# A change to a kernel

A Trainium2 kernel in raw Bass. Each change is traced through the code before it is run; then its result is given, and at the end why.

## The inputs

From the reference program:

~~~python
D_MODEL = 2048
BATCH = 1
SEQ = 256
DEPTH = 1
DEC_BATCH = 8
DEC_SEQ = 1
PAST_LEN = 2048
PAGE_SIZE = 128
D_MIX = D_MODEL
D_CONF = D_MIX // 2
D_LRU = D_MIX - D_CONF
N_CONF_GROUPS = 8
N_LRU_HEADS = 8
LRU_HEAD_DIM = D_LRU // N_LRU_HEADS
CONF_KERNEL = 31
LRU_CONV = 4
LRU_C = 8.0
N_GROUPS = 4
EXPERTS_PER_GROUP = 8
N_EXPERTS = N_GROUPS * EXPERTS_PER_GROUP
TOP_K = 2
D_EXPERT = D_MODEL // 4
D_PLE = 256
EPS = 1e-6
D_IN = 2 * D_CONF + 2 * D_LRU
kernel_name = "hybrid_conformer_rglru_hmoe_step"
~~~

The reference program's inputs, by name, type and shape:

~~~text
x_prompt: float32 [1, 256, 2048]
x_sample: float32 [8, 1, 2048]
state_conf_conv: float32 [1, 8, 30, 1024]
state_lru_conv: float32 [1, 8, 3, 1024]
state_lru_h: float32 [1, 8, 1024]
p_prompt: float32 [1, 1, 256, 256]
p_sample: float32 [1, 8, 1, 256]
norm1_g: float32 [1, 2048]
w_in: float32 [1, 2048, 4096]
b_in: float32 [1, 4096]
conf_dw_w: float32 [1, 31, 1024]
conf_dw_b: float32 [1, 1024]
conf_ln_g: float32 [1, 1024]
conf_ln_b: float32 [1, 1024]
lru_conv_w: float32 [1, 4, 1024]
lru_conv_b: float32 [1, 1024]
lru_wa: float32 [1, 8, 128, 128]
lru_ba: float32 [1, 8, 128]
lru_wx: float32 [1, 8, 128, 128]
lru_bx: float32 [1, 8, 128]
lru_lambda: float32 [1, 1024]
w_out: float32 [1, 2048, 2048]
norm2_g: float32 [1, 2048]
w_grp: float32 [1, 2048, 4]
b_grp: float32 [1, 4]
w_rt: float32 [1, 2048, 32]
b_rt: float32 [1, 32]
w_gate: float32 [1, 32, 2048, 512]
w_up: float32 [1, 32, 2048, 512]
w_down: float32 [1, 32, 512, 2048]
ple_norm_g: float32 [1, 2048]
w_ple: float32 [1, 256, 2048]
w_pg: float32 [1, 2048, 2048]
b_pg: float32 [1, 2048]
final_g: float32 [2048]
~~~

## The kernel

This version passes the check below. Parts that the changes do not touch are left out, as marked.

~~~python
import numpy as np
import concourse.bass as bass
from concourse import mybir
from concourse.alu_op_type import AluOpType as ALU
ACT = mybir.ActivationFunctionType
F32 = mybir.dt.float32
I32 = mybir.dt.int32
U32 = mybir.dt.uint32
AX = mybir.AxisListType.X
D = 2048
SEQ = 256
NB = 8
TOK = SEQ + NB
DC = 1024
CK = 31
LK = 4
E = 32
NG = 4
EG = E // NG
F = D // 4
DP = 256
EPS = 1e-6
P = 128
KD = D // P
TC = DC // P
ROWS = [P, P, NB]
NS = 12
CH_IN = 32
CH_OUT = 16
CH_PLE = 2
CH_FRONT = CH_IN + CH_OUT + CH_PLE
CH_EXP = 12
CH_PG0 = CH_FRONT + E * CH_EXP
WIN = 64
NSLOT = 2 * TOK
XW = NSLOT + WIN
HALF = NSLOT // 2
R_BIG = 37888
YROWS = -(-2 * XW // (2 * P)) * 2 * P
MAX_OVER = NSLOT // WIN
V_CW = 0
V_N1, V_PN, V_BIN, V_BPG, V_DWB, V_LNG, V_LNB = 248, 264, 280, 312, 328, 336, 344
V_LW, V_LB, V_BA, V_BX, V_LAM, V_H0 = 352, 384, 392, 400, 408, 416
NV = 480
GROUP_COL = [0, 256, 512, 768, 2048, 2560, 3072, 3584]
UW = CK - 1 + TOK
LW = LK - 1 + TOK
CT_IN, CT_OUT, CT_PLE, CT_PG = 0, 32, 48, 64
def build(nc, a, o):
    top = [((nc.sbuf_base + 31) // 32) * 32]
    def region(size):
        at = top[0]
        top[0] += size
        assert top[0] <= nc.sbuf_usable_end, (top[0], nc.sbuf_usable_end)
        return at
    def place(name, shape, dt, at):
        return nc.alloc_sbuf_tensor_at(name, shape, dt, offset=at)
    def sem(name):
        return nc.alloc_semaphore(name)
    r_ring = region(NS * 8192)
    r_h = region(3 * 8192)
    r_big = region(R_BIG)
    r_xs = region(3 * 8192)
    r_xt = region(KD * TOK * 4)
    r_const = region(10616)
    ring = place("ring", [P, NS, D], F32, r_ring)
    h = place("h", [P, 3, D], F32, r_h)
    U = place("U", [P, TC, UW], F32, r_big)
    at = r_big + TC * UW * 4
    mix = place("mix", [P, KD, TOK], F32, at)
    stage = place("stage", [P, 2, DC], F32, at)
# ... lines 72 to 74 left out
    at += KD * TOK * 4
    L = place("L", [P, TC, LW], F32, at)
    at += TC * LW * 4
    wr = place("wr", [P, KD, NG + E], F32, at)
    at += KD * (NG + E) * 4
    br = place("br", [P, NG + E], F32, at)
    at += 160
    htail = place("htail", [P, TC, NB + 1], F32, at)
    at += 288
    assert at <= r_big + R_BIG
    sdump2 = place("sdump2", [P, 512], F32, r_big + 4 * 8192)
    ysb = place("ysb", [P, 2, D // 2], F32, r_big)
    g0 = place("g0", [P, 3, D], F32, r_big)
    hg = place("hg", [P, 3, D], F32, r_big)
    fing = place("fing", [P, D], F32, r_big + 3 * 8192)
    xdump = place("xdump", [P, 2, D], F32, r_xs)
    sdump = place("sdump", [P, 512], F32, r_xs + 12288)
    dg = place("dg", [P, 3, P], F32, r_xs + 16896)
    g1 = place("g1", [P, 3, D], F32, r_xs + 16896)
    lxc = place("lxc", [P, TC, TOK], F32, r_xs)
    wa = place("wa", [P, TC, P], F32, r_xs + 8448)
    wx = place("wx", [P, TC, P], F32, r_xs + 8448 + 4096)
    R = place("R", [P, 4, TOK], F32, r_xs + 16640)
    I = place("I", [P, 2, TOK], F32, r_xs + 20864)
    sc_out = place("sc_out", [P, DC], F32, r_xs)
    sl_out = place("sl_out", [P, DC], F32, r_xs + 4096)
    sh_out = place("sh_out", [P, DC], F32, r_xs + 8192)
    pleT = place("pleT", [P, KD, TOK], F32, r_xs)
    xT = place("xT", [P, KD, TOK], F32, r_xt)
    hT = place("hT", [P, 2, TOK], F32, r_xt)
    onehot = place("onehot", [P, 3, XW], F32, r_xt)
    iota = place("iota", [P, XW], F32, r_xt + 7104)
    rxT = place("rxT", [P, 3, TOK], F32, r_xt + 13632)
    prow = place("prow", [P, 3, DP], F32, r_xt + 8448)
    pT = place("pT", [P, 2, TOK], F32, r_xt + 11520)
    xwin = place("xwin", [P, KD, WIN], F32, r_xt + 7104)
    hid = place("hid", [P, 4, WIN], F32, r_xt + 11200)
    sgl = place("sgl", [P, F], F32, r_xt + 12224)
    at = r_const
    ident = place("ident", [P, P], F32, at)
    ones = place("ones", [P, P], F32, at + 512)
    vT = place("vT", [P, NV], F32, at + 1024)
    T = place("T", [P, 4, TOK], F32, at + 2944)
    pconv = place("pconv", [P, TC, NB], F32, at + 2944)
    sqp = place("sqp", [P, 3, 4], F32, r_const + 10560)
    g2n = place("g2n", [P, KD], F32, r_const + 10496)
    zeros = place("zeros", [P, 512], F32, at + 3200)
    sq = place("sq", [P, 2, TOK], F32, at + 7168)
    plru = place("plru", [P, TC, NB], F32, at + 7168)
    sg = place("sg", [P, TOK], F32, at + 9280)
    g2 = place("g2", [P, KD], F32, at + 10336)
    negc = place("negc", [P, TC], F32, at + 10400)
    ssum = place("ssum", [P, 4], F32, at + 10432)
# ... lines 128 to 133 left out
    def rt(name, shape, dt=F32):
        n = 4
        for s in shape[1:]:
            n *= s
        x = place(name, shape, dt, ra + rsz[0])
        rsz[0] += (n + 31) // 32 * 32
        assert rsz[0] <= 7392
        return x
    offs = rt("offs", [1, 64], I32)
    wts = rt("wts", [P, 2, 3])
    rowix = rt("rowix", [P, 2, 3], I32)
# ... lines 145 to 176 left out
    ps = nc.alloc_psum_tensor("ps", [P, 8, 512], F32)
    y_dram = nc.dram_tensor("y_sorted", (YROWS, D), F32, kind="Internal").ap()
    ov_dram = nc.dram_tensor("over_table", (MAX_OVER, 2), I32, kind="Internal").ap()
# ... lines 180 to 203 left out
    acc_full = sem("acc_full")
# ... lines 205 to 238 left out
    logits_full = sem("logits_full")
    softmax_in = sem("softmax_in")
    softmax_out = sem("softmax_out")
    assigned = sem("assigned")
    ranks_full = sem("ranks_full")
    table_ready = sem("table_ready")
    table_out = sem("table_out")
    hot_ready = sem("hot_ready")
    onehot_ready = sem("onehot_ready")
    p_turned = sem("p_turned")
    pT_ready = sem("pT_ready")
    y_out = sem("y_out")
    expert_steps = ("gathered", "window", "products", "silu", "gated", "turned", "hid", "down", "evac")
    main = {n: sem(f"main_{n}") for n in expert_steps}
    extra = {n: sem(f"extra_{n}") for n in expert_steps}
    over_loaded = sem("over_loaded")
    over_out = sem("over_out")
    over_free = sem("over_free")
    rows_back = [sem(f"rows_back{c}") for c in range(3)]
    h2_ready = sem("h2_ready")
    pg_ready = sem("pg_ready")
    prod_ready = sem("prod_ready")
    y_ready = sem("y_ready")
    y_act = sem("y_act")
    out_done = sem("out_done")
# ... lines 264 to 283 left out
    def freed(n):
        return n + 1 if n < CT_OUT else n + 1 - KD
    def used(n):
        if n < CH_IN + CH_OUT:
            if n % 4 == 3:
                return acc_full, n + 1
            return chunk_used, 3 * (n // 4) + n % 4 + 1
        if n < CH_FRONT:
            return acc_full, CT_PG
        m = n - CH_PG0
        if m % 4 == 3:
            return acc_full, CT_PG + m + 1
        return chunk_used, 3 * (CH_IN + CH_OUT) // 4 + 6 * E + 3 * (m // 4) + m % 4 + 1
    def used_expert(e, j):
        if j in (6, 7):
            return main["products"], e + 1
        if j == CH_EXP - 1:
            return main["down"], e + 1
        part = j // 2 if j < 8 else j - 5
        return chunk_used, e * 6 + (3 * (CH_IN + CH_OUT) // 4 + part + 1)
    def gate_tail(m):
        return sq[:, m % 2, :]
    def slot(n):
        return n % NS
    def slot_count(n):
        return 16 * sum(2 if m < CH_IN // 2 else 1 for m in range(slot(n), n + 1, NS))
    gate_v = a["w_gate"].rearrange("l e (p k) f -> p (l e) (k f)", k=KD)
    up_v = a["w_up"].rearrange("l e (p k) f -> p (l e) (k f)", k=KD)
    def down_view(e, t):
        return a["w_down"].rearrange("l e (t p) d -> t p (l e) d", p=P)[t, :, bass.ds(e, 1), :]
    def expert_view(e, j):
        if j < 8:
            return (gate_v, up_v)[j % 2][:, bass.ds(e, 1), j // 2 * D:(j // 2 + 1) * D]
        return down_view(e, j - 8)
    @block.sync
    def _(sp):
        def load(n):
# ... lines 321 to 325 left out
            if w == 256:
                dst = ring[:, slot(n), :].rearrange("p (k h c) -> p k h c", c=w, h=2)
                for half in range(2):
                    sp.dma_start(dst[:, :, half, :], src[half]).then_inc(slot_loaded[slot(n)], 16)
            else:
                dst = ring[:, slot(n), :].rearrange("p (k c) -> p k c", c=w)
# ... lines 332 to 353 left out
        with sp.If(n_over > 0):
            sp.wait_ge(main["down"], E)
            with sp.Fori(0, n_over) as i:
                e = sp.value_load(ov_dram[bass.ds(i, 1), 0:1], min_val=0, max_val=E - 1)
# ... lines 358 to 370 left out
    def _(pool):
        pool.memset(ident[:, :], 0.0).then_inc(consts_ready, 1)
        pool.memset(ones[:, :], 1.0).then_inc(consts_ready, 1)
        pool.memset(U[:, :, 0:CK - 1], 0.0).then_inc(consts_ready, 1)
        pool.memset(L[:, :, 0:LK - 1], 0.0).then_inc(consts_ready, 1)
        pool.memset(zeros[:, :], 0.0).then_inc(zeros_ready, 1)
        pool.wait_ge(consts_ready, 4)
        pool.affine_select(out=ident[:, :], in_=ident[:, :], compare_op=ALU.not_equal, fill=1.0,
                           base=0, pattern=[[-1, P]], channel_multiplier=1).then_inc(consts_ready, 1)
        pool.dma_start(o["conf_sample"][0, :, 0:CK - 2, :], a["state_conf_conv"][0, :, 1:CK - 1, :])\
            .then_inc(state_out, 16)
        pool.dma_start(o["lru_sample"][0, :, 0:LK - 2, :], a["state_lru_conv"][0, :, 1:LK - 1, :])\
            .then_inc(state_out, 16)
        pool.wait_ge(acc_full, 8)
        pool.wait_ge(zeros_ready, 1)
        for x in range(2):
            pool.dma_start(y_dram[x * YROWS // 2:(x + 1) * YROWS // 2, :].rearrange("(p r) (a b) -> p (r a) b", p=P, b=512),
                           zeros[:, :].unsqueeze(1).broadcast_to([P, YROWS // P * 2, 512])).then_inc(y_out, 16)
        pool.wait_ge(tail_taken, 1)
        pool.dma_start(o["conf_prompt"][0, 0, :, :], sc_out[0:CK - 1, :]).then_inc(state_out, 16)
# ... lines 391 to 401 left out
        pool.iota(i32r[:, :], [[1, E]], base=0, channel_multiplier=0,
                  allow_small_or_imprecise_dtypes=True).then_inc(iotas_ready, 1)
        pool.iota(win64[:, :], [[WIN, 4]], base=WIN, channel_multiplier=0,
                  allow_small_or_imprecise_dtypes=True).then_inc(iotas_ready, 1)
        pool.iota(pidx[:, :], [[0, 1]], base=0, channel_multiplier=1,
                  allow_small_or_imprecise_dtypes=True).then_inc(iotas_ready, 1)
        pool.wait_ge(acc_full, CT_OUT)
        pool.dma_start(prow[:, 0:2, :], a["p_prompt"][0, 0].rearrange("(c p) d -> p c d", p=P)).then_inc(p_loaded, 16)
        pool.dma_start(prow[0:NB, 2, :], a["p_sample"][0, :, 0, :]).then_inc(p_loaded, 16)
        pool.wait_ge(p_turned, 2)
        pool.iota(iota[:, :], [[1, XW]], base=0, channel_multiplier=0,
                  allow_small_or_imprecise_dtypes=True).then_inc(iotas_ready, 1)
        pool.wait_ge(table_ready, 1)
        pool.dma_start(ov_dram[:, :], otabi[0:MAX_OVER, :]).then_inc(table_out, 16)
        def rows_of(row):
            return y_dram[bass.ds(row, WIN), :].rearrange("r (h c) -> h r c", h=2)
        with pool.Fori(0, E, 2) as e2:
            for par in range(2):
                start = pool.value_load(offs[0:1, bass.ds(e2 + par, 1)], min_val=0, max_val=NSLOT)
                pool.wait_ge(main["evac"], 2 * (e2 + par) + 2)
                pool.wait_ge(y_out, 16 * (e2 + par + 2))
                pool.dma_start(rows_of(start), ysb[:, par, :]).then_inc(y_out, 16)
        pool.wait_ge(table_out, 16)
        n_over = pool.value_load(offs[0:1, 40:41], min_val=0, max_val=MAX_OVER)
        pool.wait_ge(y_out, 16 * (E + 2))
        with pool.If(n_over > 0):
            pool.sem_inc(over_free, 1)
            with pool.Fori(0, n_over) as i:
                start = pool.value_load(ov_dram[bass.ds(i, 1), 1:2], min_val=0, max_val=NSLOT)
                pool.wait_ge(extra["evac"], 2 * i + 2)
                pool.dma_start(rows_of(start + XW), ysb[:, 0, :]).then_inc(over_out, 16)
                pool.wait_ge(over_out, 16 * (i + 1))
                pool.sem_inc(over_free, 1)
        for c in (2, 0, 1):
            r = ROWS[c]
            for q, g in ((0, g0), (1, g1)):
                pool.indirect_dma_start(g[0:r, c, :], None, y_dram[:, :],
                                        bass.IndirectOffsetOnAxis(ap=rowix[0:r, q, c:c + 1], axis=0))\
                    .then_inc(rows_back[c], 16)
        pool.wait_ge(state_out, 16 * 8)
    @block.tensor
    def _(pe):
        def turn(out, src, r):
            if r == P:
                return pe.transpose(out, src, ident[:, :])
            return pe.matmul(out, src, ident[:, :], start=True, stop=True)
        def dense(n, chunk0, rhs, kt, wait_k=None):
            if CT_OUT <= n - 3 < CT_PLE:
                pe.wait_ge(hT_ready, n - 3 - CT_OUT + 1)
            elif n >= 3:
                pe.wait_ge(acc_free, freed(n - 3))
            for k in range(kt):
                if kt == KD:
                    ch, kk = chunk0 + k // 4, k % 4
                    w = ring[:, slot(ch), kk * 512 + (n % 4) * P:kk * 512 + (n % 4) * P + P]
                    first, done = n % 4 == 0 and kk == 0, n % 4 == 3 and kk == 3
                else:
                    ch = chunk0 + k
                    w = ring[:, slot(ch), (n - CT_PLE) * P:(n - CT_PLE + 1) * P]
                    first, done = n == CT_PLE, False
                if first:
                    pe.wait_ge(slot_loaded[slot(ch)], slot_count(ch))
                if wait_k:
                    wait_k(k)
                mm = pe.matmul(ps[:, n % 3, 0:TOK], w, rhs[:, k, :], start=(k == 0), stop=(k == kt - 1))
                if done and k < kt - 1:
                    mm.then_inc(chunk_used, 1)
            mm.then_inc(acc_full, 1)
        pe.wait_ge(consts_ready, 5)
        pe.wait_ge(rows_loaded, 16 * N_ROWS)
        widths = [P, 120, 104, P, 16]
        c0 = 0
        for b in range(5):
            w = widths[b]
            last = pe.transpose(ps[:, 7, c0:c0 + w], vrow[0:w, b, :], ident[0:w, 0:w])
            c0 += w
        last.then_inc(vec_turned, 1)
        def turn_states(first):
            if first == 0:
                pe.wait_ge(late_rows, 32)
            for j in range(first, first + 4):
                if j >= 4:
                    pe.wait_ge(state_used, j - 3)
                b = 3 + j % 4
                pe.transpose(ps[:, b, 0:120], stage[0:120, 0, j * P:(j + 1) * P], ident[0:120, 0:120])
                pe.transpose(ps[:, b, 120:240], stage[0:120, 1, j * P:(j + 1) * P], ident[0:120, 0:120])\
                    .then_inc(state_turned, 1)
        def turn_lru_states():
            pe.wait_ge(vec_ready, 1)
            for j in range(TC):
                last = pe.transpose(ps[:, 7, j * 24:(j + 1) * 24], lstage[0:24, j * P:(j + 1) * P], ident[0:24, 0:24])
            last.then_inc(state_turned, 1)
        def turn_x(base, src, ready):
            pe.wait_ge(dg_ready, ready)
            for k in range(KD):
                if k >= 4:
                    if k % 2 == 0:
                        pe.wait_ge(xT_dve, base + k // 2 - 1)
                    else:
                        pe.wait_ge(xT_act, base + k // 2 - 1)
                for c in range(3):
                    r = ROWS[c]
                    last = pe.matmul(ps[:, 3 + k % 4, c * P:c * P + r], src(c, k), dg[0:r, c, 0:r], start=True, stop=True)
                last.then_inc(x_turned, 1)
        turn_x(0, lambda c, k: h[0:ROWS[c], c, k * P:(k + 1) * P], 3)
        def lru_gates(j):
            if j == 0:
                pe.wait_ge(gates_loaded, 32)
            pe.wait_ge(lconv_done, j + 1)
            if j >= 1:
                pe.wait_ge(gates_taken, j)
            pe.matmul(ps[:, 3, 0:TOK], wa[:, j, :], lxc[:, j, :], start=True, stop=True)
            pe.matmul(ps[:, 4, 0:TOK], wx[:, j, :], lxc[:, j, :], start=True, stop=True).then_inc(gates_full, 1)
        def mean():
            pe.wait_ge(conv_done, TC)
            for j in range(TC):
                mm = pe.matmul(ps[:, 6, 0:TOK], ones[:, :], mix[:, j, :], start=(j == 0), stop=(j == TC - 1))
            mm.then_inc(mean_full, 1)
        def var(p):
            pe.wait_ge(sq_ready, 2 * p + 2)
            for j in range(2 * p, 2 * p + 2):
                mm = pe.matmul(ps[:, 7, 0:TOK], ones[:, :], sq[:, j % 2, :], start=(j == 0), stop=(j == TC - 1))
            mm.then_inc(sq_used, 1)
        def wait_xT(k):
            if k % 2 == 0:
                pe.wait_ge(xT_dve, k // 2 + 1)
            else:
                pe.wait_ge(xT_act, k // 2 + 1)
        for n in range(CT_OUT):
            dense(n, 4 * (n // 4), xT, KD, wait_xT if n == 0 else None)
            if n < 2:
                turn_states(4 * n)
# ... lines 534 to 541 left out
        def wait_mix(k):
            if k < TC:
                pe.wait_ge(mixc_ready, k + 1)
            else:
                pe.wait_ge(mixr_ready, k - TC + 1)
        def turn_back(m, base_free):
            pe.wait_ge(hT_ready, m + 1)
            if m >= 2:
                pe.wait_ge(h_added, m - 1)
            for c in range(3):
                r = ROWS[c]
                last = turn(ps[0:r, 3 + m % 2, c * P:(c + 1) * P], hT_tile(m)[:, c * P:c * P + r], r)
            last.then_inc(h_turned, 1)
        def hT_tile(m):
            return hT[:, m % 2, :]
        def turn_tails(which):
            if which:
                pe.wait_ge(tail_taken, which)
            pe.wait_ge(rx_ready, 2 * which + 1)
            for j in range(TC):
                src, r = [(U[:, j, SEQ:UW], CK - 1 + NB), (L[:, j, SEQ:LW], LK - 1 + NB), (htail[:, j, :], 1 + NB)][which]
                last = turn(ps[0:r, 5 + j // 4, (j % 4) * P:(j % 4 + 1) * P], src, r)
            last.then_inc(tail_turned, 1)
        def turn_router(m):
            pe.wait_ge(h_added, m + 1)
            if m:
                pe.wait_ge(rx_ready, m)
            if m in (1, 3, 5):
                pe.wait_ge(tail_taken, m // 2 + 1)
            for c in range(3):
                r = ROWS[c]
                last = pe.transpose(ps[:, 6, c * P:c * P + r], h[0:r, c, m * P:(m + 1) * P], ident[0:r, 0:r])
            last.then_inc(r_turned, 1)
        def logits(m):
            if m == 0:
                pe.wait_ge(router_loaded, 16 * 4)
            pe.wait_ge(rx_ready, m + 1)
            for c in range(3):
                r = ROWS[c]
                mm = pe.matmul(ps[0:r, 7, c * 64:c * 64 + NG + E], rxT[:, m % 3, c * P:c * P + r], wr[:, m, :],
                               start=(m == 0 and c == 0), stop=(m == KD - 1), skip_group_check=True)
            if m == KD - 1:
                mm.then_inc(logits_full, 1)
        for n in range(CT_OUT, CT_PLE):
            m = n - CT_OUT
            dense(n, CH_IN + 4 * (m // 4), mix, KD, wait_mix if m == 0 else None)
            if m >= 1:
                turn_back(m - 1, 0)
# ... lines 590 to 595 left out
            if m in (8, 9):
# ... lines 597 to 602 left out
                for c in range(3):
                    r = ROWS[c]
                    last = pe.transpose(ps[:, 5, c * P:c * P + r], prow[0:r, c, k * P:(k + 1) * P], ident[0:r, 0:r])
                last.then_inc(p_turned, 1)
        turn_back(KD - 1, 0)
# ... lines 608 to 617 left out
        for c in range(3):
            r = ROWS[c]
            for cc in range(c + 1):
                rr = ROWS[cc]
                pe.matmul(ps[0:r, 6, c * 64:c * 64 + E], ones[0:rr, 0:r] if cc < c else tri[0:r, 0:r],
                          asg[0:rr, cc, :], start=(cc == 0), stop=(cc == c))
        for c in range(3):
            mm = pe.matmul(ps[:, 6, 192:192 + E], ones[0:ROWS[c], :], asg[0:ROWS[c], c, :],
                           start=(c == 0), stop=(c == 2))
        mm.then_inc(ranks_full, 1)
        for n in range(CT_PLE + 12, CT_PG):
            dense(n, CH_IN + CH_OUT, pT, 2)
        def gather(start, sems):
            for k in range(KD):
                for c in range(3):
                    r = ROWS[c]
                    mm = pe.matmul(ps[:, 4 + k // 8, k % 8 * WIN:(k % 8 + 1) * WIN], h[0:r, c, k:D:KD],
                                   onehot[0:r, c, bass.ds(start, WIN)], start=(c == 0), stop=(c == 2))
            mm.then_inc(sems["gathered"], 1)
        pe.wait_ge(onehot_ready, 3)
        gather(0, main)
        pe.wait_ge(acc_free, freed(CT_PG - 1))
        def expert(i, sems, slots, loaded, release_chunks, following=None):
            pe.wait_ge(sems["window"], i + 1)
            for j in range(4):
                loaded(2 * j)
                loaded(2 * j + 1)
                for kk in range(4):
                    k = 4 * j + kk
                    for part in range(2):
                        mm = pe.matmul(ps[part * WIN:(part + 1) * WIN, 0, :], xwin[:, k, :],
                                       ring[:, slots[2 * j + part], kk * F:(kk + 1) * F],
                                       start=(k == 0), stop=(k == KD - 1))
                if j < 3 and release_chunks:
                    mm.then_inc(chunk_used, 1)
            mm.then_inc(sems["products"], 1)
            if following is not None:
                gather(following, sems)
            pe.wait_ge(sems["gated"], i + 1)
            for t in range(4):
                mm = pe.matmul(ps[:, 1, t * WIN:(t + 1) * WIN], sgl[WIN:2 * WIN, t * P:(t + 1) * P],
                               ident[WIN:2 * WIN, WIN:2 * WIN], start=True, stop=True)
            mm.then_inc(sems["turned"], 1)
            pe.wait_ge(sems["hid"], i + 1)
            for t in range(4):
                loaded(8 + t)
                for b in range(2):
                    for half in range(2):
                        q = 2 * half + b
                        mm = pe.matmul(ps[half * WIN:(half + 1) * WIN, 2 + b, :], hid[:, t, :],
                                       ring[:, slots[8 + t], q * 512:(q + 1) * 512], start=(t == 0), stop=(t == 3))
                if t < 3 and release_chunks:
                    mm.then_inc(chunk_used, 1)
            mm.then_inc(sems["down"], 1)
        main_slots = [slot(CH_FRONT + j) for j in range(CH_EXP)]
        def main_expert(e, following):
            def main_loaded(j):
                pe.wait_ge(slot_loaded[main_slots[j]], e * 16 + slot_count(CH_FRONT + j))
            expert(e, main, main_slots, main_loaded, True, following)
        pe.wait_ge(table_ready, 1)
        with pe.Fori(0, E - 1) as e:
            main_expert(e, pe.value_load(offs[0:1, bass.ds(e + 1, 1)], min_val=0, max_val=NSLOT))
        main_expert(E - 1, None)
        pe.wait_ge(table_out, 16)
        n_over = pe.value_load(offs[0:1, 40:41], min_val=0, max_val=MAX_OVER)
        with pe.If(n_over > 0):
            with pe.Fori(0, n_over) as i:
                gather(pe.value_load(ov_dram[bass.ds(i, 1), 1:2], min_val=0, max_val=NSLOT), extra)
                def over_wait(j):
                    if j == 0:
                        pe.wait_ge(over_loaded, 16 * CH_EXP * (i + 1))
                expert(i, extra, list(range(CH_EXP)), over_wait, False)
        turn_x(8, lambda c, k: h[0:ROWS[c], c, k * P:(k + 1) * P], 6)
        def wait_xT3(k):
            if k % 2 == 0:
                pe.wait_ge(xT_dve, 8 + k // 2 + 1)
            else:
                pe.wait_ge(xT_act, 8 + k // 2 + 1)
        def turn_prod(m):
            pe.wait_ge(prod_ready, m + 1)
            if m >= 2:
                pe.wait_ge(h_added, KD + m - 1)
            for c in range(3):
                r = ROWS[c]
                last = turn(ps[0:r, 3 + m % 2, c * P:(c + 1) * P], pleT[:, m, c * P:c * P + r], r)
            last.then_inc(h_turned, 1)
        for n in range(CT_PG, CT_PG + KD):
            dense(n, CH_PG0 + 4 * ((n - CT_PG) // 4), xT, KD, wait_xT3 if n == CT_PG else None)
            if n > CT_PG:
                turn_prod(n - CT_PG - 1)
        turn_prod(KD - 1)
    @block.scalar
    def _(act):
        order = [0]
        def step(ins):
            order[0] += 1
            ins.then_inc(act_order, 1)
        def link(ins):
            step(ins)
            act.wait_ge(act_order, order[0])
        sums = [0]
        def squares(dst, src, out):
            if sums[0]:
                act.wait_ge(ssq_act, sums[0])
            sums[0] += 1
            act.activation(dst, src, ACT.Square, accum_out=out).then_inc(ssq_act, 1)
# ... lines 724 to 736 left out
        def take_xT(base, gain):
            for k in range(1, KD, 2):
                act.wait_ge(x_turned, 2 * base + k + 1)
                act.activation(xT[:, k, :], ps[:, 3 + k % 4, 0:TOK], ACT.Copy, scale=gain(k)).then_inc(xT_act, 1)
        take_xT(0, lambda k: vT[:, V_N1 + k:V_N1 + k + 1])
        act.wait_ge(x_turned, KD)
# ... lines 743 to 748 left out
        def quarter_squares(q, base, dump):
            act.wait_ge(h_added, base + 4 * q + 4)
            for c in range(3):
                r = ROWS[c]
                squares(dump[0:r, :], h[0:r, c, 512 * q:512 * (q + 1)], sqp[0:r, c, q:q + 1])
        def gates(j):
            act.wait_ge(gates_full, j + 1)
            if j >= 4:
                act.wait_ge(scan_done, 1)
            act.activation(R[:, j % 4, :], ps[:, 3, 0:TOK], ACT.Sigmoid, bias=vT[:, V_BA + j:V_BA + j + 1])
            if j >= 2:
                act.wait_ge(i_used, j - 1)
            act.activation(I[:, j % 2, :], ps[:, 4, 0:TOK], ACT.Sigmoid, bias=vT[:, V_BX + j:V_BX + j + 1])\
                .then_inc(gates_taken, 1)
# ... lines 763 to 776 left out
        for n in range(CT_OUT):
# ... lines 778 to 780 left out
            bank = ps[:, n % 3, 0:TOK]
            act.wait_ge(acc_full, n + 1)
            if g < 4 and i < 2:
                act.activation(U[:, 2 * g + i, CK - 1:], bank, ACT.Identity, bias=bias).then_inc(acc_free, 1)
# ... lines 785 to 816 left out
        def take_router(m):
            act.wait_ge(r_turned, m + 1)
            act.activation(rxT[:, m % 3, :], ps[:, 6, 0:TOK], ACT.Copy, scale=g2n[:, m:m + 1]).then_inc(rx_ready, 1)
        for m in range(KD):
            n = CT_OUT + m
            act.wait_ge(acc_full, n + 1)
            if m >= 2:
                act.wait_ge(h_turned, m - 1)
            act.activation(hT[:, m % 2, :], ps[:, n % 3, 0:TOK], ACT.Copy).then_inc(hT_ready, 1)
            if m >= 2:
                take_router(m - 2)
            if m % 4 == 1 and m > 4:
                quarter_squares(m // 4 - 1, 0, sdump)
            if m in (9, 10):
                act.wait_ge(p_turned, m - 8)
                act.activation(pT[:, m - 9, :], ps[:, 5, 0:TOK], ACT.Copy).then_inc(pT_ready, 1)
        take_router(KD - 2)
        take_router(KD - 1)
# ... lines 835 to 838 left out
        for m in range(KD):
            n = CT_PLE + m
            if m == 12:
                act.wait_ge(softmax_in, 1)
                act.activation(gex[:, :, :], gex[:, :, :], ACT.Exp)
                act.activation(ex[:, :], ex[:, :], ACT.Exp).then_inc(softmax_out, 1)
            act.wait_ge(acc_full, n + 1)
            act.activation(pleT[:, m, :], ps[:, n % 3, 0:TOK], ACT.Copy).then_inc(acc_free, 1)
        for c in range(3):
            r = ROWS[c]
            act.wait_ge(hot_ready, c + 1)
            act.activation(onehot[0:r, c, :], onehot[0:r, c, :], ACT.Copy, scale=rstd[0:r, c:c + 1]).then_inc(onehot_ready, 1)
        def expert(i, par, sems):
            act.wait_ge(sems["products"], i + 1)
            act.activation(sgl[WIN:2 * WIN, :], ps[0:WIN, 0, :], ACT.Silu).then_inc(sems["silu"], 1)
            act.wait_ge(sems["down"], i + 1)
            if sems is main:
                act.wait_ge(y_out, (i + 1) * 16)
            act.activation(ysb[:, par, 0:512], ps[:, 2, :], ACT.Copy).then_inc(sems["evac"], 1)
        act.wait_ge(table_ready, 1)
        with act.Fori(0, E, 2) as e2:
            for par in range(2):
                expert(e2 + par, par, main)
        act.wait_ge(table_out, 16)
        n_over = act.value_load(offs[0:1, 40:41], min_val=0, max_val=MAX_OVER)
        with act.If(n_over > 0):
            with act.Fori(0, n_over) as i:
                act.wait_ge(over_free, i + 1)
                expert(i, 0, extra)
        for n, c in enumerate((2, 0, 1)):
            r = ROWS[c]
            act.wait_ge(h2_ready, n + 1)
            squares(g0[0:r, c, :], h[0:r, c, :], ssum[0:r, c:c + 1])
        act.wait_ge(ms_ready, 3)
        act.activation(ssum[:, 0:3], ssum[:, 0:3], ACT.Sqrt).then_inc(root_ready, 1)
        act.dma_start(fing[:, :], a["final_g"].partition_broadcast(P)).then_inc(fing_loaded, 16)
        take_xT(8, lambda k: vT[:, V_PN + k:V_PN + k + 1])
        for m in range(KD):
            n = CT_PG + m
            act.wait_ge(acc_full, n + 1)
            if m >= 2:
                act.wait_ge(prod_ready, m - 1)
            act.activation(gate_tail(m), ps[:, n % 3, 0:TOK], ACT.Sigmoid,
                           bias=vT[:, V_BPG + m:V_BPG + m + 1]).then_inc(acc_free, 1)
            if m % 4 == 2 and m > 4:
                quarter_squares(m // 4 - 1, KD, sdump2)
        quarter_squares(3, KD, sdump2)
        act.wait_ge(ms_ready, 4)
        act.activation(ssum[:, 0:3], ssum[:, 0:3], ACT.Sqrt).then_inc(root_ready, 1)
        act.wait_ge(dg_ready, 7)
        act.activation(hg[:, 1, :], hg[:, 1, :], ACT.Copy, scale=rstd[:, 1:2]).then_inc(y_act, 1)
        act.wait_ge(y_act, 1)
        act.dma_start(o["y_prompt"][0, P:2 * P, :], hg[:, 1, :]).then_inc(out_done, 16)
    @block.vector
    def _(dve):
        order = [0]
        def step(ins):
            order[0] += 1
            ins.then_inc(dve_order, 1)
            return order[0]
        def link(ins):
            dve.wait_ge(dve_order, step(ins))
        def stt(out, in0, s, in1, op0, op1):
            return dve.scalar_tensor_tensor(out=out, in0=in0, scalar=s, in1=in1, op0=op0, op1=op1)
        def inverse_rms(n):
            dve.tensor_scalar(ssum[:, 0:3], ssum[:, 0:3], 1.0 / D, EPS, ALU.mult, ALU.add).then_inc(ms_ready, 1)
            dve.wait_ge(root_ready, n)
            return dve.reciprocal(rstd[:, 0:3], ssum[:, 0:3])
        def diagonals():
            for c in range(3):
                r = ROWS[c]
                dve.tensor_scalar(dg[0:r, c, 0:r], ident[0:r, 0:r], rstd[0:r, c:c + 1], None, ALU.mult)\
                    .then_inc(dg_ready, 1)
        dve.memset(ssum[:, :], 1.0).then_inc(ssum_set, 1)
# ... lines 913 to 923 left out
        def take_xT(base, gain):
            for k in range(0, KD, 2):
                dve.wait_ge(x_turned, 2 * base + k + 1)
                dve.tensor_scalar(xT[:, k, :], ps[:, 3 + k % 4, 0:TOK], gain(k), None, ALU.mult).then_inc(xT_dve, 1)
        take_xT(0, lambda k: vT[:, V_N1 + k:V_N1 + k + 1])
        dve.wait_ge(act_order, 3)
# ... lines 930 to 938 left out
        link(dve.tensor_tensor(t, t, ln1, ALU.add))
        dve.tensor_scalar(negc[:, :], t, -8.0, None, ALU.mult).then_inc(vec_ready, 1)
        link(dve.memset(sqp[:, :, :], 0.0))
        cw = vT[:, 0:TC * (CK - 1)].rearrange("p (t c) -> p c t", c=TC)
# ... lines 943 to 984 left out
        def lconv(j):
            dve.wait_ge(acc_free, 16 + j + 1)
            for t in range(LK):
                w = vT[:, V_LW + t * TC + j:V_LW + t * TC + j + 1]
                if t == 0:
                    link(dve.tensor_scalar(lxc[:, j, 0:SEQ], L[:, j, 0:SEQ], w, vT[:, V_LB + j:V_LB + j + 1],
                                           ALU.mult, ALU.add))
                else:
                    link(stt(lxc[:, j, 0:SEQ], L[:, j, t:t + SEQ], w, lxc[:, j, 0:SEQ], ALU.mult, ALU.add))
            stt(lxc[:, j, SEQ:TOK], L[:, j, LW - NB:LW], w, plru[:, j, :], ALU.mult, ALU.add).then_inc(lconv_done, 1)
        def gated(j):
            dve.wait_ge(gates_taken, j + 1)
            dve.tensor_tensor(lxc[:, j, :], lxc[:, j, :], I[:, j % 2, :], ALU.mult).then_inc(i_used, 1)
# ... lines 998 to 1019 left out
        def gelu_mul(j):
            dve.wait_ge(acc_free, 24 + j + 1)
            dve.tensor_tensor(mix[:, TC + j, :], mix[:, TC + j, :], gate_buf[j % 2][:, :], ALU.mult)\
                .then_inc(mixr_ready, 1)
# ... lines 1024 to 1049 left out
        def add_back(m, base):
            dve.wait_ge(h_turned, base + m + 1)
            b = ps[:, 3 + m % 2, :]
            cols = slice(m * P, (m + 1) * P)
            dve.tensor_tensor(h[:, 0:2, cols], h[:, 0:2, cols], b[:, 0:2 * P].rearrange("p (c d) -> p c d", c=2), ALU.add)
            dve.tensor_tensor(h[0:NB, 2, cols], h[0:NB, 2, cols], b[0:NB, 2 * P:3 * P], ALU.add).then_inc(h_added, 1)
# ... lines 1056 to 1116 left out
        for q in range(2):
            link(dve.tensor_tensor(prod[:, :, :], oh[:, q, :, :], rank[:, :, :], ALU.mult))
            link(dve.tensor_reduce(rnk[:, q, :], prod[:, :, :], AX, ALU.add))
            link(dve.tensor_tensor(prod[:, :, :], oh[:, q, :, :], off[:, :].unsqueeze(1).broadcast_to([P, 3, E]), ALU.mult))
            link(dve.tensor_reduce(pos[:, q, :], prod[:, :, :], AX, ALU.add))
        link(dve.tensor_tensor(pos[:, :, :], pos[:, :, :], rnk[:, :, :], ALU.add))
        dve.wait_ge(iotas_ready, 6)
        for c in range(3):
            r = ROWS[c]
            link(dve.tensor_scalar(onehot[0:r, c, :], iota[0:r, :], pos[0:r, 0, c:c + 1], None, ALU.is_equal))
            stt(onehot[0:r, c, :], iota[0:r, :], pos[0:r, 1, c:c + 1], onehot[0:r, c, :], ALU.is_equal, ALU.add)\
                .then_inc(hot_ready, 1)
        dve.wait_ge(softmax_out, 1)
        link(dve.tensor_reduce(gw[:, :], gex[:, :, :], AX, ALU.add))
        link(dve.tensor_scalar(wts[:, 1, :], ex[:, :], 1.0, None, ALU.add))
        link(dve.tensor_tensor(gw[:, :], gw[:, :], wts[:, 1, :], ALU.mult))
        link(dve.reciprocal(wts[:, 0, :], gw[:, :]))
        link(dve.tensor_tensor(wts[:, 1, :], wts[:, 0, :], ex[:, :], ALU.mult))
        link(dve.tensor_scalar(rnk[:, :, :], rnk[:, :, :], float(WIN), float(XW), ALU.is_ge, ALU.mult))
        link(dve.tensor_tensor(rowix[:, :, :], pos[:, :, :], rnk[:, :, :], ALU.add))
        link(dve.tensor_copy(offs[0:1, 0:E], off[0:1, :]))
        link(dve.memset(offs[0:1, E:E + 1], NSLOT))
        cb = cnt[:, :].unsqueeze(2).broadcast_to([P, E, 4])
        wb = win64[:, :].unsqueeze(1).broadcast_to([P, E, 4])
        link(dve.tensor_tensor(over[:, :, :], cb, wb, ALU.is_gt))
        ov = over[:, :, :].rearrange("p e c -> p (e c)")
        oi = oidx[:, :, :].rearrange("p e c -> p (e c)")
        link(dve.tensor_tensor_scan(oi, ones[:, :], ov, 0.0, ALU.mult, ALU.add))
        link(dve.tensor_copy(offs[0:1, 40:41], oi[0:1, E * 4 - 1:E * 4]))
        link(dve.tensor_tensor(oi, oi, ov, ALU.subtract))
        link(dve.tensor_scalar(osel[:, :, :], oidx[:, :, :], pidx[:, 0:1], None, ALU.is_equal))
        link(dve.tensor_tensor(osel[:, :, :], osel[:, :, :], over[:, :, :], ALU.mult))
        link(dve.tensor_tensor(opr[:, :, :], osel[:, :, :], i32r[:, :].unsqueeze(2).broadcast_to([P, E, 4]), ALU.mult))
        link(dve.tensor_reduce(otab[:, 0:1], opr[:, :, :].rearrange("p e c -> p (e c)"), AX, ALU.add))
        link(dve.tensor_tensor(opr[:, :, :], off[:, :].unsqueeze(2).broadcast_to([P, E, 4]), wb, ALU.add))
        link(dve.tensor_tensor(opr[:, :, :], opr[:, :, :], osel[:, :, :], ALU.mult))
        link(dve.tensor_reduce(otab[:, 1:2], opr[:, :, :].rearrange("p e c -> p (e c)"), AX, ALU.add))
        dve.tensor_copy(otabi[:, :], otab[:, :]).then_inc(table_ready, 1)
        dve.wait_ge(acc_full, CT_PG)
        def take_window(i, sems):
            dve.wait_ge(sems["gathered"], i + 1)
            dve.tensor_tensor(xwin[:, :, :], ps[:, 4:6, :].rearrange("p b (k w) -> p (b k) w", w=WIN),
                              g2[:, :].unsqueeze(2).broadcast_to([P, KD, WIN]), ALU.mult).then_inc(sems["window"], 1)
        def expert(i, sems):
            dve.wait_ge(sems["silu"], i + 1)
            dve.tensor_tensor(sgl[WIN:2 * WIN, :], sgl[WIN:2 * WIN, :], ps[WIN:2 * WIN, 0, :], ALU.mult)\
                .then_inc(sems["gated"], 1)
            dve.wait_ge(sems["turned"], i + 1)
            dve.tensor_copy(hid[:, :, :].rearrange("p t w -> p (t w)"), ps[:, 1, 0:4 * WIN]).then_inc(sems["hid"], 1)
        def take_results(i, par, sems):
            dve.wait_ge(sems["down"], i + 1)
            if sems is main:
                dve.wait_ge(y_out, (i + 1) * 16)
            dve.tensor_copy(ysb[:, par, 512:1024], ps[:, 3, :]).then_inc(sems["evac"], 1)
        take_window(0, main)
        with dve.Fori(0, E - 2, 2) as e2:
            for par in range(2):
                expert(e2 + par, main)
                take_window(e2 + par + 1, main)
                take_results(e2 + par, par, main)
        expert(E - 2, main)
        take_window(E - 1, main)
        take_results(E - 2, 0, main)
        expert(E - 1, main)
        take_results(E - 1, 1, main)
        dve.wait_ge(table_out, 16)
        n_over = dve.value_load(offs[0:1, 40:41], min_val=0, max_val=MAX_OVER)
        with dve.If(n_over > 0):
            with dve.Fori(0, n_over) as i:
                take_window(i, extra)
                expert(i, extra)
                take_results(i, 0, extra)
        for c in (2, 0, 1):
            r = ROWS[c]
            dve.wait_ge(rows_back[c], 32)
            link(stt(h[0:r, c, :], g0[0:r, c, :], wts[0:r, 0, c:c + 1], h[0:r, c, :], ALU.mult, ALU.add))
            stt(h[0:r, c, :], g1[0:r, c, :], wts[0:r, 1, c:c + 1], h[0:r, c, :], ALU.mult, ALU.add).then_inc(h2_ready, 1)
        dve.wait_ge(ssq_act, 2 + 12 + 3)
        link(inverse_rms(3))
        diagonals()
        take_xT(8, lambda k: vT[:, V_PN + k:V_PN + k + 1])
        dve.wait_ge(fing_loaded, 16)
        def final_gain(q):
            cols = slice(512 * q, 512 * (q + 1))
            dve.wait_ge(h_added, KD + 4 * q + 4)
            dve.tensor_tensor(hg[:, 0:2, cols], h[:, 0:2, cols], fing[:, cols].unsqueeze(1).broadcast_to([P, 2, 512]),
                              ALU.mult)
            link(dve.tensor_tensor(hg[0:NB, 2, cols], h[0:NB, 2, cols], fing[0:NB, cols], ALU.mult))
        for m in range(KD):
            dve.wait_ge(acc_free, freed(CT_PG + m))
            dve.tensor_tensor(pleT[:, m, :], pleT[:, m, :], gate_tail(m), ALU.mult).then_inc(prod_ready, 1)
            if m:
                add_back(m - 1, KD)
            if m and m % 4 == 0:
                final_gain(m // 4 - 1)
        add_back(KD - 1, KD)
# ... lines 1213 to 1217 left out
        for c in (2, 0):
            r = ROWS[c]
            dve.tensor_scalar(hg[0:r, c, :], hg[0:r, c, :], rstd[0:r, c:c + 1], None, ALU.mult).then_inc(y_ready, 1)
    block.__exit__(None, None, None)
N_ROWS = 17
def row_loads(a, vrow, stage, lstage, g2):
    def rows(x):
        return x.rearrange("l (r p) -> (l r) p", p=P)
    cw = a["conf_dw_w"].rearrange("l t (c p) -> (l t c) p", p=P)
# ... lines 1227 to 1229 left out
    for name, n in (("norm1_g", 16), ("ple_norm_g", 16), ("b_in", 32), ("b_pg", 16), ("conf_dw_b", 8),
                    ("conf_ln_g", 8), ("conf_ln_b", 8)):
        yield vrow[at:at + n, 2, :], rows(a[name])
        at += n
    yield vrow[0:32, 3, :], a["lru_conv_w"].rearrange("l t (c p) -> (l t c) p", p=P)
# ... lines 1235 to 1243 left out
INPUTS = ["x_prompt", "x_sample", "state_conf_conv", "state_lru_conv", "state_lru_h", "p_prompt", "p_sample",
# ... lines 1245 to 1247 left out
OUTPUTS = [("y_prompt", (1, SEQ, D)), ("y_sample", (NB, 1, D)), ("conf_prompt", (1, 1, CK - 1, DC)),
           ("conf_sample", (1, NB, CK - 1, DC)), ("lru_prompt", (1, 1, LK - 1, DC)),
           ("lru_sample", (1, NB, LK - 1, DC)), ("h_prompt", (1, 1, DC)), ("h_sample", (1, NB, DC))]
def kernel(**inputs):
# ... lines 1252 to 1257 left out
    for name in INPUTS:
        x = _np.ascontiguousarray(inputs[name])
        arrays[f"in_{name}_dram"] = x
        a[name] = nc.dram_tensor(f"in_{name}_dram", x.shape, _mybir.dt.from_np(x.dtype), kind="ExternalInput").ap()
    for name, shape in OUTPUTS:
        o[name] = nc.dram_tensor(f"out_{name}_dram", shape, _mybir.dt.float32, kind="ExternalOutput").ap()
# ... lines 1264 to 1267 left out
~~~

## The check

Each version is built for the chip and then run in the instruction-level simulator with its race detector on. The run must end, and the outputs must be finite and agree with the reference within bounds. A version can fail by a data race, a semaphore race, a deadlock, NaN or inf, wrong values, a read of memory that it has not written, or a refusal by the build. The simulator fills memory that was never written with NaN and refuses most reads of bytes that still belong to an earlier tile. The race detector takes semaphore waits and drains, with what follows from them, as order. Queue order serves between TensorE's matmuls and transposes, except in the row-tile case below; on another engine it does not order a compute instruction's write after an earlier compute instruction's read, whatever the distance. It also counts as data races, when nothing orders them, two engines on one PSUM bank and 32-partition quadrant, reads included; two matmuls from different row tiles of one tiling mode into one bank and quadrant; and two Pool instructions in which different Q7 cores both read or both write the same 16 partitions, the cores being counted from each operand's start partition. A wait on an engine's compute instruction covers its earlier compute instructions. Most reads of SBUF or PSUM bytes last written under another tensor's name are refused, padding included.

## Change 1, to the kernel above

~~~diff
--- before.py
+++ after.py
@@ -84,6 +84,7 @@
     assert at <= r_big + R_BIG
     sdump2 = place("sdump2", [P, 512], F32, r_big + 4 * 8192)
     ysb = place("ysb", [P, 2, D // 2], F32, r_big)
+    xrow = place("xrow", [P, 2, 512], F32, r_big + 8192)
     g0 = place("g0", [P, 3, D], F32, r_big)
     hg = place("hg", [P, 3, D], F32, r_big)
     fing = place("fing", [P, D], F32, r_big + 3 * 8192)
@@ -109,6 +110,7 @@
     pT = place("pT", [P, 2, TOK], F32, r_xt + 11520)
     xwin = place("xwin", [P, KD, WIN], F32, r_xt + 7104)
     hid = place("hid", [P, 4, WIN], F32, r_xt + 11200)
+    wslot = place("wslot", [P, 3, WIN], F32, r_xt + 14272)
     sgl = place("sgl", [P, F], F32, r_xt + 12224)
     at = r_const
     ident = place("ident", [P, P], F32, at)
@@ -248,7 +250,7 @@
     p_turned = sem("p_turned")
     pT_ready = sem("pT_ready")
     y_out = sem("y_out")
-    expert_steps = ("gathered", "window", "products", "silu", "gated", "turned", "hid", "down", "evac")
+    expert_steps = ("slots", "gathered", "rows", "rows_turned", "window", "products", "silu", "gated", "turned", "hid", "down", "evac")
     main = {n: sem(f"main_{n}") for n in expert_steps}
     extra = {n: sem(f"extra_{n}") for n in expert_steps}
     over_loaded = sem("over_loaded")
@@ -415,8 +417,17 @@
         pool.dma_start(ov_dram[:, :], otabi[0:MAX_OVER, :]).then_inc(table_out, 16)
         def rows_of(row):
             return y_dram[bass.ds(row, WIN), :].rearrange("r (h c) -> h r c", h=2)
+        def take_slots(start, sems):
+            pool.tensor_copy(wslot[:, 0:2, :], onehot[:, 0:2, bass.ds(start, WIN)])
+            pool.tensor_copy(wslot[0:NB, 2, :], onehot[0:NB, 2, bass.ds(start, WIN)]).then_inc(sems["slots"], 1)
+        pool.wait_ge(onehot_ready, 3)
+        pool.wait_ge(acc_full, CT_PG)
+        take_slots(0, main)
         with pool.Fori(0, E, 2) as e2:
             for par in range(2):
+                following = pool.value_load(offs[0:1, bass.ds(e2 + par + 1, 1)], min_val=0, max_val=NSLOT)
+                pool.wait_ge(main["gathered"], e2 + par + 1)
+                take_slots(following, main)
                 start = pool.value_load(offs[0:1, bass.ds(e2 + par, 1)], min_val=0, max_val=NSLOT)
                 pool.wait_ge(main["evac"], 2 * (e2 + par) + 2)
                 pool.wait_ge(y_out, 16 * (e2 + par + 2))
@@ -428,6 +439,7 @@
             pool.sem_inc(over_free, 1)
             with pool.Fori(0, n_over) as i:
                 start = pool.value_load(ov_dram[bass.ds(i, 1), 1:2], min_val=0, max_val=NSLOT)
+                take_slots(start, extra)
                 pool.wait_ge(extra["evac"], 2 * i + 2)
                 pool.dma_start(rows_of(start + XW), ysb[:, 0, :]).then_inc(over_out, 16)
                 pool.wait_ge(over_out, 16 * (i + 1))
@@ -627,17 +639,26 @@
         mm.then_inc(ranks_full, 1)
         for n in range(CT_PLE + 12, CT_PG):
             dense(n, CH_IN + CH_OUT, pT, 2)
-        def gather(start, sems):
-            for k in range(KD):
+        def gather(i, sems):
+            pe.wait_ge(sems["slots"], i + 1)
+            for b in range(2):
                 for c in range(3):
                     r = ROWS[c]
-                    mm = pe.matmul(ps[:, 4 + k // 8, k % 8 * WIN:(k % 8 + 1) * WIN], h[0:r, c, k:D:KD],
-                                   onehot[0:r, c, bass.ds(start, WIN)], start=(c == 0), stop=(c == 2))
+                    for half in range(2):
+                        q = 2 * half + b
+                        mm = pe.matmul(ps[half * WIN:(half + 1) * WIN, 4 + b, :].rearrange("w (k p) -> w k p", k=4),
+                                       wslot[0:r, c, :],
+                                       h[0:r, c, :].rearrange("t (p k) -> t k p", k=KD)[:, 4 * q:4 * q + 4, :],
+                                       start=(c == 0), stop=(c == 2))
             mm.then_inc(sems["gathered"], 1)
-        pe.wait_ge(onehot_ready, 3)
-        gather(0, main)
+        def turn_rows(i, sems):
+            pe.wait_ge(sems["rows"], 2 * i + 2)
+            for b in range(2):
+                for kk in range(4):
+                    last = pe.transpose(ps[:, 6 + b, kk * P:(kk + 1) * P], xrow[:, b, kk * P:(kk + 1) * P], ident[:, :])
+            last.then_inc(sems["rows_turned"], 1)
         pe.wait_ge(acc_free, freed(CT_PG - 1))
-        def expert(i, sems, slots, loaded, release_chunks, following=None):
+        def expert(i, sems, slots, loaded, release_chunks, following=False):
             pe.wait_ge(sems["window"], i + 1)
             for j in range(4):
                 loaded(2 * j)
@@ -651,8 +672,8 @@
                 if j < 3 and release_chunks:
                     mm.then_inc(chunk_used, 1)
             mm.then_inc(sems["products"], 1)
-            if following is not None:
-                gather(following, sems)
+            if following:
+                gather(i + 1, sems)
             pe.wait_ge(sems["gated"], i + 1)
             for t in range(4):
                 mm = pe.matmul(ps[:, 1, t * WIN:(t + 1) * WIN], sgl[WIN:2 * WIN, t * P:(t + 1) * P],
@@ -668,21 +689,25 @@
                                        ring[:, slots[8 + t], q * 512:(q + 1) * 512], start=(t == 0), stop=(t == 3))
                 if t < 3 and release_chunks:
                     mm.then_inc(chunk_used, 1)
+                if t == 1 and following:
+                    turn_rows(i + 1, sems)
             mm.then_inc(sems["down"], 1)
         main_slots = [slot(CH_FRONT + j) for j in range(CH_EXP)]
         def main_expert(e, following):
             def main_loaded(j):
                 pe.wait_ge(slot_loaded[main_slots[j]], e * 16 + slot_count(CH_FRONT + j))
             expert(e, main, main_slots, main_loaded, True, following)
-        pe.wait_ge(table_ready, 1)
+        gather(0, main)
+        turn_rows(0, main)
         with pe.Fori(0, E - 1) as e:
-            main_expert(e, pe.value_load(offs[0:1, bass.ds(e + 1, 1)], min_val=0, max_val=NSLOT))
-        main_expert(E - 1, None)
+            main_expert(e, True)
+        main_expert(E - 1, False)
         pe.wait_ge(table_out, 16)
         n_over = pe.value_load(offs[0:1, 40:41], min_val=0, max_val=MAX_OVER)
         with pe.If(n_over > 0):
             with pe.Fori(0, n_over) as i:
-                gather(pe.value_load(ov_dram[bass.ds(i, 1), 1:2], min_val=0, max_val=NSLOT), extra)
+                gather(i, extra)
+                turn_rows(i, extra)
                 def over_wait(j):
                     if j == 0:
                         pe.wait_ge(over_loaded, 16 * CH_EXP * (i + 1))
@@ -848,22 +873,31 @@
             r = ROWS[c]
             act.wait_ge(hot_ready, c + 1)
             act.activation(onehot[0:r, c, :], onehot[0:r, c, :], ACT.Copy, scale=rstd[0:r, c:c + 1]).then_inc(onehot_ready, 1)
-        def expert(i, par, sems):
+        def take_rows(i, sems):
+            act.wait_ge(sems["gathered"], i + 1)
+            act.activation(xrow[:, 0, :], ps[:, 4, :], ACT.Copy).then_inc(sems["rows"], 1)
+        def expert(i, par, sems, following=False):
             act.wait_ge(sems["products"], i + 1)
             act.activation(sgl[WIN:2 * WIN, :], ps[0:WIN, 0, :], ACT.Silu).then_inc(sems["silu"], 1)
+            if following:
+                take_rows(i + 1, sems)
             act.wait_ge(sems["down"], i + 1)
             if sems is main:
                 act.wait_ge(y_out, (i + 1) * 16)
             act.activation(ysb[:, par, 0:512], ps[:, 2, :], ACT.Copy).then_inc(sems["evac"], 1)
         act.wait_ge(table_ready, 1)
-        with act.Fori(0, E, 2) as e2:
+        take_rows(0, main)
+        with act.Fori(0, E - 2, 2) as e2:
             for par in range(2):
-                expert(e2 + par, par, main)
+                expert(e2 + par, par, main, True)
+        expert(E - 2, 0, main, True)
+        expert(E - 1, 1, main)
         act.wait_ge(table_out, 16)
         n_over = act.value_load(offs[0:1, 40:41], min_val=0, max_val=MAX_OVER)
         with act.If(n_over > 0):
             with act.Fori(0, n_over) as i:
                 act.wait_ge(over_free, i + 1)
+                take_rows(i, extra)
                 expert(i, 0, extra)
         for n, c in enumerate((2, 0, 1)):
             r = ROWS[c]
@@ -1153,10 +1187,15 @@
         link(dve.tensor_reduce(otab[:, 1:2], opr[:, :, :].rearrange("p e c -> p (e c)"), AX, ALU.add))
         dve.tensor_copy(otabi[:, :], otab[:, :]).then_inc(table_ready, 1)
         dve.wait_ge(acc_full, CT_PG)
+        def take_rows(i, sems):
+            dve.wait_ge(sems["gathered"], i + 1)
+            dve.tensor_copy(xrow[:, 1, :], ps[:, 5, :]).then_inc(sems["rows"], 1)
         def take_window(i, sems):
-            dve.wait_ge(sems["gathered"], i + 1)
-            dve.tensor_tensor(xwin[:, :, :], ps[:, 4:6, :].rearrange("p b (k w) -> p (b k) w", w=WIN),
-                              g2[:, :].unsqueeze(2).broadcast_to([P, KD, WIN]), ALU.mult).then_inc(sems["window"], 1)
+            dve.wait_ge(sems["rows_turned"], i + 1)
+            dve.tensor_tensor(xwin[:, :, :].rearrange("p (h x) w -> p x h w", h=2),
+                              ps[:, 6:8, :].rearrange("p b (k h w) -> p (b k) h w", h=2, w=WIN),
+                              g2[:, :].rearrange("p (h x) -> p x h", h=2).unsqueeze(3).broadcast_to([P, 8, 2, WIN]),
+                              ALU.mult).then_inc(sems["window"], 1)
         def expert(i, sems):
             dve.wait_ge(sems["silu"], i + 1)
             dve.tensor_tensor(sgl[WIN:2 * WIN, :], sgl[WIN:2 * WIN, :], ps[WIN:2 * WIN, 0, :], ALU.mult)\
@@ -1168,13 +1207,16 @@
             if sems is main:
                 dve.wait_ge(y_out, (i + 1) * 16)
             dve.tensor_copy(ysb[:, par, 512:1024], ps[:, 3, :]).then_inc(sems["evac"], 1)
+        take_rows(0, main)
         take_window(0, main)
         with dve.Fori(0, E - 2, 2) as e2:
             for par in range(2):
                 expert(e2 + par, main)
+                take_rows(e2 + par + 1, main)
                 take_window(e2 + par + 1, main)
                 take_results(e2 + par, par, main)
         expert(E - 2, main)
+        take_rows(E - 1, main)
         take_window(E - 1, main)
         take_results(E - 2, 0, main)
         expert(E - 1, main)
@@ -1183,6 +1225,7 @@
         n_over = dve.value_load(offs[0:1, 40:41], min_val=0, max_val=MAX_OVER)
         with dve.If(n_over > 0):
             with dve.Fori(0, n_over) as i:
+                take_rows(i, extra)
                 take_window(i, extra)
                 expert(i, extra)
                 take_results(i, 0, extra)
~~~

### Trace

1. The diff, hunk by hunk.
- `xrow` is placed at r_big + 8192, shape [P,2,512].
- `wslot` is placed at r_xt + 14272, shape [P,3,64].
- Three step semaphores are added in each set: slots, rows, rows_turned.
- Pool: `take_slots` copies the one-hot window into `wslot`, once before the main loop, once per trip for the following expert, and once per overflow trip.
- PE: `gather` swaps operands, so rows go to banks 4 and 5. `turn_rows` transposes `xrow` into banks 6 and 7. The PE waits on onehot_ready and table_ready go.
- ACT: `take_rows` copies bank 4; the loop is split at E - 2.
- DVE: `take_rows` copies bank 5; `take_window` now reads banks 6 and 7.

2. Bytes of `wslot`. 3*64*4 = 768, so 14272..15040 of 16896. `sgl` is 12224 + 2048 = 14272, so they only touch. `rxT` (13632..16800) is overlapped. Is `rxT` finished? Pool runs `pool.wait_ge(acc_full, CT_PG)`; PE issues the last dense product after the logits matmuls, and those waited on rx_ready for ACT's writes. Closed.

3. Bytes of `xrow`. 8192..12288 of r_big, after `ysb` (0..8192). It covers the end of `U` (9408 bytes), the start of `mix` and `stage`, and later `g0[:,1,0:1024]`. `mix` and `stage` were consumed by PE before gather(0), and the first `xrow` writes wait on `gathered`. Lines 72 to 74 are left out, so other aliases there stay unjudged. On the far side, Pool issues the `g0` DMAs after `evac` reached 64. That follows `down` of expert 31, after turn_rows(31) in PE order. Closed.

4. Written before read. `wslot[0:r, c, :]` is read with r = 128, 128, 8; the two Pool copies write exactly those rows. Their source `onehot` is complete after `pool.wait_ge(onehot_ready, 3)`; at start 528 the window ends at 592 = XW, in bounds. `slots` sits on the second copy, and a wait on it covers the first. `xrow` is filled for all 128 partitions because halves 0 and 1 of `gather` fill 0..63 and 64..127 of each bank.

5. Index map. Bank 4 + b, partition 64*half + w, column kk*128 + p holds the sum over tokens of h[t, p*16 + 4q + kk], with q = 2*half + b. So k = 8*half + 4b + kk. The transpose gives ps[p, 6+b, kk*128 + 64*half + w]. `take_window` reads it as x = 4b + kk, h = half, and writes `xwin` "(h x)" = 8*half + x, the same k. `g2` uses the same split. The merge (b k) is legal: b steps 512 = 4*128. For k = 13: half 1, b 1, kk 1, x = 5, 8 + 5 = 13. Values agree with the old xwin[p,k,w].

6. Legality. Each gather matmul has 512 fp32 columns, one bank, output partitions 0 or 64. `start=(c == 0)` clears the bank only in the quadrants written (the Trainium skill's PSUM page), so the two halves do not clear each other. All of the gather's row tiles begin at partition 0. The DVE product has three free dims per operand; the Trainium skill's DVE operand page gives three 3-D patterns to that layout, and its SBUF page counts partitions separately. Only one input is PSUM. Pool touches SBUF only.

7. PSUM reuse. Does gather(i+1) overwrite rows being copied? PE passed `rows` >= 2i+2 in turn_rows(i) earlier. Does turn_rows(i+1) overwrite banks 6 and 7 while DVE reads? Expert i began with `window` >= i+1. First trip: bank 6 ranks and bank 7 logits were read by DVE before its take_rows(0), which turn_rows(0) needs through `rows` >= 2. Bank 5's pT copy and banks 3 and 4's add-backs precede onehot_ready by their chain to `slots`. Afterwards, turn_x(8) writes banks 3 to 6: the last `window` and `rows` waits have passed, and dg_ready follows the evacuations. Closed.

8. SBUF reuse. `xrow` for i+1 is written after `gathered` i+2, whose matmuls follow the transposes of i on PE. `wslot` for e+1 is written after `gathered` >= e+1. `xwin` i+1 is written after `rows_turned` i+2, after products of i. Closed by those counts.

9. Can one engine meet `rows` 2i+2 alone? ACT's next take_rows needs `gathered` i+2, which PE gives only after that wait. No.

10. Progress, trip 0. slots 1, gathered 1, rows 2, rows_turned 1, window 1, products 1. Pool passes gathered 1 and gives slots 2; gather(1) gives gathered 2. ACT: silu, then take_rows(1). DVE: gated, hid, take_rows(1), rows 4. PE after t = 1 passes 4, gives rows_turned 2, finishes down. ACT and DVE evacuate, and Pool stores. Middle trip 15: Pool gives slots 17 after evac 30, which depends only on trip 14 and earlier ones. Last: ACT's loop covers 0..29, expert 30 takes rows 31, expert 31 takes none; DVE matches. gathered ends at 32, rows at 64. Overflow: Pool raises over_free before take_slots(i, extra), PE gathers, ACT and DVE copy, evac follows. No cycle.

11. The extra Pool trip. At e = 31 Pool loads offs[32] = NSLOT and copies again, making slots 33, on which nobody waits. It reads `onehot` and writes `wslot`, bytes that xT later overwrites. What orders it? xT follows x_turned, dg_ready, ssq_act, h2_ready, rows_back. Those rows_back increments come from DMAs Pool issues after this copy, after waits on evac 64 and y_out 16*(E+2). If a wait on a Pool DMA covers earlier Pool instructions, as the check states for an engine's instruction, it closes. The Trainium skill's GPSIMD page warns that consecutive Pool instructions are no barrier between cores, so this link is the least firm. With overflow present, take_slots(0, extra) writes `wslot` after that same copy with the same core mapping (both start at partition 0), so no two different cores write the same partitions; that meets only the different-core rule, and the two writes of the same bytes would still need a wait or an explicit drain between them.

12. The removed PE waits: table_ready guarded value loads now gone; the remaining `offs` load follows table_out, which follows table_ready. onehot_ready is inherited through `slots`.

13. Weighing. Mapping, counts and banks hold on every trip. The riskiest access is the unused 33rd Pool copy against xT's later writes; the line that closes it is `dve.wait_ge(rows_back[c], 32)`, if the DMA carries Pool's earlier work. If it did not, a data race would come first. The forecast is a pass with that reservation.

Verdict before the run: it passes the check (chance of passing: 73 in 100).

### Result

The version failed with a data race.

~~~text
RaceCondition: Single-core race (core 0)
WRITE(g1_70) without proper synchronization with prior op WRITE(wslot_89) which is Pool instruction #126, but this WRITE is only synchronized with Pool instructions through #124. The current op is SDMA packets on SWDGE queue 0 (qPoolDynamic) engines 0,1,2,3,4,5,6,7 (#46 on engine 0).
Prior Instruction I-611 :  PL TensorCopy out=[dt.float32@wslot_89_set:[[192, 128], [1, 128]]] in=[dt.float32@onehot_82_set:R[Pool_tmp_614][[1776, 128], [592, 2], [1, 64]]] 
Current Instruction I-724 :  PL DMACopy out=[dt.float32@g1_70_set+4096:[[6144, 8], [1, 2048]]] in=[dt.float32@y_sorted_set:[[2048, 1280], [1, 2048]], dt.int32@rowix_110_set+5:[[6, 8], [1, 1]], R[Pool_last_index_722]] queue=qPoolDynamic mode=Copy oob_is_err=True cce_op=AluOpType.bypass single_packet=False ant_dge_precooked=False  update:S[rows_back2]+=16
~~~

## Trying a fix

Step 11 singled out the unused 33rd copy and the weak link, but tested it against `xT`, not `g1`. The message names Pool instruction #126, the write of `wslot[:, 0:2, :]`, while the current `g1[0:8, 2, :]` DMA is synchronized with Pool only through #124. `g1` chunk 2 starts at r_xs + 16896 + 16384, which is r_xt + 8704, and ends at r_xt + 16896, so it covers `wslot` at 14272..15040. The added `take_slots(following, main)` sets this off: at e = 31 it raises `slots` to 33, beyond the 32 that PE waits for, so neither `evac` nor `y_out` covers it. Issuing a DMA from Pool is no completion wait. Pool must wait for 33; before the overflow branch, one wait protects both paths, the `onehot` reads included.

~~~diff
--- before.py
+++ after.py
@@ -436,4 +436,5 @@
         n_over = pool.value_load(offs[0:1, 40:41], min_val=0, max_val=MAX_OVER)
         pool.wait_ge(y_out, 16 * (E + 2))
+        pool.wait_ge(main["slots"], E + 1)
         with pool.If(n_over > 0):
             pool.sem_inc(over_free, 1)
~~~

The initial call and 32 loop trips give exactly `E + 1` increments, all issued before the wait, so it cannot deadlock. It covers both final copies, orders the `g0` and `g1` DMAs after them, and passes that order to `xT` through `rows_back`. No space or count changes. The remaining risk is a second fault in the tail or in overflow work that the stopped run had not reached; the recounted banks and aliases there look closed. Chance of passing: 90 in 100.

The patched version passed the check.

The run confirms the first try: the race is gone and no second fault followed; the patched version was not run on a chip. The patch cures the fault by waiting for the completion of both final copies. It keeps the whole change and gives up only the chance for Pool's last copies to run on past that point. Leaving out the unused last copy in the main loop would be another way to mend it; that was not run.

## Why change 1 failed

The deciding rule comes from the race report: neither issue from Pool's queue nor the wait on an earlier DMA's `y_out` orders a Pool copy before a later DMA that Pool issues. Before the change Pool's last compute write there was `iota`, ordered through `iotas_ready`, which DVE awaited, and `table_ready`. On a chip the outcome is not run: the Trainium skill's GPSIMD page says completion gates only what waits on the semaphore, yet expert 31 leaves a long gap, so harm is possible but unsettled.

The trace in hindsight. Step 11 found the right instruction, "making slots 33, on which nobody waits", but tested it only against `xT` and against the overflow's `take_slots(0, extra)`. It took the `rows_back` DMAs as the ordering link and never looked at where those DMAs write. Step 2 listed `sgl` as touching `wslot` and `rxT` as overlapping it, and omitted `g1`; of the two gather targets, step 3 looked only at `g0`, for `xrow`.

The last copies also read columns 528 to 592 of all three parts of `onehot`, bytes that `g1[:, 1, :]` covers (r_xt + 512 to 8704). That pair is not in the message, and the patched version orders it too.

Step 11's "If a wait on a Pool DMA covers earlier Pool instructions" was left as an assumption; the message contradicts it. Step 13 therefore weighed the right copy only against `xT`, a later write than the one reported, called it closed by `rows_back` on that assumption, and forecast a pass with that reservation.

To carry over. When a loop prefetches one trip too many, leave the last unconsumed copy out, or see that some wait covers it before the bytes it writes or reads are reused. Check it against every later tensor placed over those bytes, including those that begin in the region before. A later DMA issued from the same queue does not order it.
